# A change to a kernel

A Trainium2 kernel in raw Bass. Each change is traced through the code before it is run; then its result is given, and at the end why.

## The inputs

From the reference program:

~~~python
D_MODEL = 1024
BATCH = 1
SEQ = 256
DEPTH = 2
GRID_W = 64
CTX_LEN = 256
QBLK = 128
ROPE_THETA = 10000.0
EPS = 1e-6
NEG = -1e30
DH = 64
N_BRANCH = 4
BR_WIDTH = 8 * DH
H_A = 8
Q_LORA = 256
KV_LORA = 128
NOPE_A = 64
ROPE_A = 32
V_A = 64
H_B = 8
KV_B = 2
WINDOW = 128
H_C = 8
KH_MAX = 8
KW = 16
H_D = 8
KV_D = 2
D_FF = 256 * (-(-8 * D_MODEL // (3 * 256)))
MOD_CHUNKS = 6
IN_SPLITS = (
    ('a_cq', Q_LORA), ('a_ckv', KV_LORA), ('a_kr', ROPE_A),
    ('b_q', H_B * DH), ('b_k', KV_B * DH), ('b_v', KV_B * DH),
    ('c_q', H_C * DH), ('c_k', H_C * DH), ('c_v', H_C * DH),
    ('d_q', H_D * DH), ('d_k', KV_D * DH), ('d_v', KV_D * DH),
    ('gate', N_BRANCH * D_MODEL),
)
IN_COLS = sum(w for _, w in IN_SPLITS)
kernel_name = 'hybrid_gated_mixer_dit'
_drawn_inputs = setup_inputs
def setup_inputs(seed: int = 0) -> dict:
    key = jax.random.key(seed)
    ks = jax.random.split(key, 23)
    f32 = jnp.float32
    def nrm(k, shape, std):
        return jax.random.normal(k, shape, f32) * std
    def gain(k, n):
        return 1.0 + 0.05 * jax.random.normal(k, (DEPTH, n), f32)
    L = DEPTH
    return {
        'x': nrm(ks[0], (BATCH, SEQ, D_MODEL), 1.0),
        'c': nrm(ks[1], (BATCH, D_MODEL), 1.0),
        'ctx': nrm(ks[2], (BATCH, CTX_LEN, D_MODEL), 1.0),
        'c_ctx': nrm(ks[3], (D_MODEL,), 1.0),
        'w_mod': nrm(ks[4], (L, D_MODEL, MOD_CHUNKS * D_MODEL), 0.5 * D_MODEL ** -0.5),
        'b_mod': nrm(ks[5], (L, MOD_CHUNKS * D_MODEL), 0.02),
        'g_pre_mix': gain(ks[6], D_MODEL),
        'g_post_mix': gain(ks[7], D_MODEL),
        'g_pre_ffn': gain(ks[8], D_MODEL),
        'g_post_ffn': gain(ks[9], D_MODEL),
        'w_in': nrm(ks[10], (L, D_MODEL, IN_COLS), D_MODEL ** -0.5),
        'g_a_q': gain(ks[11], Q_LORA),
        'g_a_kv': gain(ks[12], KV_LORA),
        'w_a_uq': nrm(ks[13], (L, Q_LORA, H_A * (NOPE_A + ROPE_A)), Q_LORA ** -0.5),
        'w_a_ukv': nrm(ks[14], (L, KV_LORA, H_A * (NOPE_A + V_A)), KV_LORA ** -0.5),
        'sink_b': nrm(ks[15], (L, H_B), 0.5),
        'rpb_c': nrm(ks[16], (L, H_C, 2 * KH_MAX - 1, 2 * KW - 1), 0.2),
        'g_d_q': gain(ks[17], DH),
        'g_d_k': gain(ks[18], DH),
        'w_branch': nrm(ks[19], (L, N_BRANCH, BR_WIDTH, D_MODEL), BR_WIDTH ** -0.5),
        'w_out': nrm(ks[20], (L, D_MODEL, D_MODEL), D_MODEL ** -0.5),
        'w_ffn_in': nrm(ks[21], (L, D_MODEL, 2 * D_FF), D_MODEL ** -0.5),
        'w_ffn_out': nrm(ks[22], (L, D_FF, D_MODEL), D_FF ** -0.5),
    }
def setup_inputs(seed=0):
    import zlib
    import numpy as np
    out = dict(_drawn_inputs(seed))
    spreads = {}
    factors = {'g_pre_mix': 3.043,
     'g_post_ffn': 2.845,
     'g_a_q': 8.0,
     'g_a_kv': 4.893,
     'sink_b': 64.0,
     'rpb_c': 6.678,
     'g_d_q': 8.0,
     'g_d_k': 8.0}
    for name, (base, spread) in spreads.items():
        noise = np.random.default_rng([zlib.crc32(name.encode()), seed]).standard_normal(out[name].shape)
        drawn = base * np.exp(spread * noise) if base else spread * noise
        out[name] = jnp.asarray(drawn.astype(out[name].dtype))
    for name, factor in factors.items():
        out[name] = (out[name] * factor).astype(out[name].dtype)
    return out
~~~

## The kernel

This version passes the check below. Parts that the changes do not touch are left out, as marked.

~~~python
from contextlib import ExitStack
import math
import numpy as np
import concourse.bass as bass
from concourse import mybir
ALU = mybir.AluOpType
ACT = mybir.ActivationFunctionType
F32 = mybir.dt.float32
F32R = mybir.dt.float32r
AX_X = mybir.AxisListType.X
P = 128
DEPTH, D, SEQ, CTX, DFF, DH = 2, 1024, 256, 256, 2816, 64
NTOK = SEQ + CTX
KT = D // P
GRID = 64
KWIN = 16
# ... lines 17 to 35 left out
SET_PLACES = {('A', 9): (0, 0, 0, 0, 0, .45, .5, .5, .7), ('B', 7): (0, .1, .2, .35, .35, .6, .7),
              ('B', 20): (-.3, -.3, -.3, -.3, -.3, 0, 0, 0, 0, 0, 0, .34, .34, .4, .4, .4, .67, .67, .67, .67),
              ('D', 9): (0, .1, .2, .3, .3, .45, .55, .75, .8),
              ('D', 24): (-.2, -.2, -.2, -.2, -.2, 0, 0, 0, 0, 0, 0, .17, .17, .34, .34, .4, .4, .5, .51, .51, .76, .76, .76, .84)}
AT_START = (3, 4)
GATES = ((((0, AT_START[0], KT), (1, 0, 4)), ((1, 4, KT),), ((2, 0, KT),), ((3, 0, KT),)),
         (((0, AT_START[1], KT), (1, 0, KT)), ((2, 0, KT),), (), ((3, 0, KT),)))
AHEAD = 4
HALF = D // 2
WARM = 26
# ... lines 46 to 51 stand in the diff
               ('cosA', 256), ('sinA', 256), ('maskC', 64), ('halves', 2), ('maskB', 512)):
    CONST[_n] = (CONST[_p][1] if CONST else 0, (CONST[_p][1] if CONST else 0) + _w)
    _p = _n
NFIRST, NKEPT, NCONST = CONST['power'][1], CONST['halves'][1], CONST['maskB'][1]
O_HI, O_LO, Q_AT, K_AT, V_AT, PT_AT = 0, 8192, 16384, 18432, 20480, 22528
ARENA = PT_AT + 4096
M_HI, M_LO = Q_AT, Q_AT + KT * NTOK
SUMS_AT = M_LO + KT * NTOK
# ... lines 60 to 64 left out
RAW_AT, P_AT, PN_AT, BT_AT = 0, 1536, 2560, 3584
FARENA = 4096
RINGS = {'acc': 3, 'raw': 3, 'rawk': 1, 'tmp': 2, 'fil': 2, 'gate0': 14, 'gate': 8, 'gate2': 8, 'Q': 2, 'K': 2, 'V': 2, 'S': 2, 'P': 2, 'Pn': 2, 'T': 1,
         'PT': 2, 'pv': 1, 'w': W_RING, 'load': L_RING, 'merge': 1, 'spare': 1, 'b3': 1, 'b4': 1, 'bias': 2, 'tab': 2, 'small': 2, 'mod': 2, 'mod1': 4, 'modf': 1}
# ... lines 69 to 76 stand in the diff
    'ysq': ('ysq_done',), 'yg': ('y_scaled',), 'ystat': ('y_mean', 'y_rstd'),
    'ysum': ('y_first',), 'hn': ('h_new',), 'hsq': ('hsq_done',), 'hsum': ('h_first',), 'hstat': ('h_mean', 'h_rstd'),
    'un_a': ('un_left',), 'un_b': ('un_right',), 'ut': ('u_turned',), 'rowput': (), 'rowget': (),
    'gmm': ('piece_used',), 'gmm_a': (), 'gmm_b': ('piece_used',),
    'stat': ('stat_sum', 'stat_mean', 'stat_rstd', 'stat_wide'),
# ... lines 82 to 85 left out
    'sc': ('scores',), 'sc2': ('scores',), 'second': ('scores',), 'mx': ('max_ready', 'negmax_ready'), 'ex': ('exp_done',),
# ... lines 87 to 159 left out
    def step(self, kind, key, **facts):
        self.steps.append((kind, key, facts))
        self.made.update((name, key) for name in SIGNALS[kind])
# ... lines 163 to 171 left out
    def gemm(self, key, pieces, src, kt_of, rows, n, frees, need=(), ring='acc'):
# ... lines 173 to 185 left out
def win_pieces(l, name, c0, cols=P, halves=None):
    starts = [OFF[name] + h * DH for h in halves] if halves else [OFF[name] + c0]
    return [dict(w='w_in', l=l, row=4 * j, nk=4, cols=cols, starts=starts) for j in range(2)]
def build_plan():
# ... lines 190 to 198 left out
        for k, ring, frees, c0, cols, n in members:
            p.take(ring, k, *frees)
            p.tile[k] = dict(group=key, ring=ring, rows=cols, n=n)
    def normed(key, l, which, side, cols, bank=None):
# ... lines 203 to 234 left out
    def begin(nm, l, which, first, nts, hooks):
# ... lines 236 to 241 left out
        def turn_in(i):
            if i < len(tiles):
                side, kt = tiles[i]
                turn(nm, side, kt, range(NTOK // P) if whole[i] else range(2 * side, 2 * side + 2))
        def scale(i):
            if i < len(tiles):
                side, kt = tiles[i]
                turned_by(nm, side, kt)
                normed((nm, side, kt), l, which, None if whole[i] else side, NTOK if whole[i] else SEQ,
                       bank=('ut', nm, side, kt))
# ... lines 252 to 260 left out
        for i in (1, 2):
            scale(i)
            turn_in(i)
            low(i - 1)
        for i, (kind, side, kt) in enumerate(parts):
            if i:
                scale(i + 2)
                turn_in(i + 2)
                low(i + 1)
            p.step(kind, (first, kt), side=side, both=both)
    p.take('acc', ('cin',), ('c_done', 0))
    p.step('cin', 0)
    nm = (0, 'pre_mix')
    def turn_in(tiles):
        for kt in tiles:
            even = kt % 2 == 0
            p.take('acc', ('xin', kt), ('xin_left' if even else 'xin_right', kt))
            p.step('xin', kt)
            p.step('xev' if even else 'xevd', kt)
    def first_rows(h, kts):
# ... lines 281 to 286 stand in the diff
    for tt in range(NTOK // P):
# ... lines 288 to 307 stand in the diff
        last = l == DEPTH - 1
        nq = SEQ if last else NTOK
        ckv, kr, cq = (l, 'ckv'), (l, 'kr'), [(l, 'cq', 0), (l, 'cq', 1)]
        nm, first = (l, 'pre_mix'), ('first', l, 'mix')
        group(first, [(ckv, 'acc', [('rawsq_ready', ckv)], QL, P, NTOK), (cq[0], 'acc', [('rawsq_ready', cq[0])], 0, P, nq),
                      (cq[1], 'spare', [('rawsq_ready', cq[1])], P, P, nq),
                      (kr, 'merge', [('raw_ready', kr)], OFF['a_kr'] - NOPE, DA, NTOK)],
              [dict(w='w_in', l=l, row=kt, nk=1, cols=OFF['b_q'], starts=[0]) for kt in range(KT)],
              nm)
        if l == 0:
            for kt in range(KT + 1):
                if kt < KT and kt != 4:
# ... lines 320 to 326 stand in the diff
                        first_columns(1)
                        normed((nm, 0, kt), 0, 0, None, NTOK)
                    p.step('gmm', (first, kt - 1), side=0, both=False)
            p.step('init', 0)
        else:
            begin(nm, l, 0, first, NTOK // P, follow)
        def proj(name, key, n, c0=0, cols=P, halves=None, frees=(), need=None):
            return p.gemm(key, win_pieces(l, name, c0, cols, halves), 'U', lambda j: range(4 * j, 4 * j + 4), cols, n,
                          frees, need or {})
        units = [('A', h, [h]) for h in range(8)] + [('B', j, [j, j + 4]) for j in range(4)] \
            + [('C', j, [2 * j, 2 * j + 1]) for j in range(4)] + [('D', j, [j, j + 4]) for j in range(4)]
# ... lines 338 to 353 left out
        def pieces_then(make, cost, count=2):
# ... lines 355 to 359 left out
        def chain(key, kind, n, make, ring, gen, free, rows=P, g=None):
# ... lines 361 to 367 left out
            def stat():
# ... lines 369 to 390 left out
        def v_chain(key, gen, free, wide, make=None):
# ... lines 392 to 519 left out
        class Filler:
# ... lines 521 to 532 left out
            def half(self):
# ... lines 534 to 835 left out
    for kind, key, _ in S:
        if kind in ('mm', 'mm_a', 'gmm', 'gmm_a', 'ym', 'ym_a') and key not in p.used:
            p.used.add(key)
            use.append(key)
    for key in use:
# ... lines 841 to 866 left out
        for i, key in enumerate(keys):
# ... lines 868 to 876 left out
def build(nc, x, c, ctx, c_ctx, w_mod, b_mod, g_pre_mix, g_post_mix, g_pre_ffn, g_post_ffn, w_in, g_a_q, g_a_kv,
# ... lines 878 to 881 left out
    count, total = {}, {}
    for kind, key, f in steps:
# ... lines 884 to 887 left out
    for what, key in plan.loads:
# ... lines 889 to 899 left out
    with ExitStack() as es:
        def sb(name, shape, dt=F32):
            return es.enter_context(nc.sbuf_tensor(name, shape, dt))
        sem = {name: es.enter_context(nc.semaphore(name)) for name in total}
        load_sem = [es.enter_context(nc.semaphore(f"load{k}")) for k in range(L_RING)]
        mod_load = [es.enter_context(nc.semaphore(f"mod_load{k}")) for k in range(RINGS['mod1'])]
        mod0_load = [[es.enter_context(nc.semaphore(f"mod0_load{h}{k}")) for k in range(KT)] for h in range(2)]
        s_first = es.enter_context(nc.semaphore("s_first"))
        s_c = es.enter_context(nc.semaphore("s_c"))
        s_const = es.enter_context(nc.semaphore("s_const"))
        s_rows = es.enter_context(nc.semaphore("s_rows"))
        s_x = [es.enter_context(nc.semaphore(f"s_x{i}")) for i in range(2)]
        s_init = es.enter_context(nc.semaphore("s_init"))
        s_tab = [es.enter_context(nc.semaphore(f"s_tab{k}")) for k in range(2)]
        s_out = es.enter_context(nc.semaphore("s_out"))
        s_back = es.enter_context(nc.semaphore("s_back"))
        s_put = [[es.enter_context(nc.semaphore(f"s_put{l}{g}")) for g in range(2)] for l in range(DEPTH)]
        s_get = [[es.enter_context(nc.semaphore(f"s_get{l}{g}")) for g in range(2)] for l in range(DEPTH)]
        gain_kept = nc.dram_tensor("gain_kept", (DEPTH, 2, 2, D), F32).ap()
        x_rows = [x.rearrange("b (t p) d -> p (b t) d", p=P), ctx.rearrange("b (t p) d -> p (b t) d", p=P)]
        H = sb("H", [P, NTOK // P, D])
        U = [sb(f"U{a}", [P, KT, NTOK], F32R) for a in ('hi', 'lo')]
# ... lines 922 to 927 stand in the diff
                ('under1', [P, 2 * QUARTER + BIAS]), ('mod_place1', [P, 2, MOD_COLS]), ('merge_sum1', [P, 4, NTOK]),
                ('under2', [P, PT_AT - 8 * QUARTER]),
                ('mod_ring1', [P, RINGS['mod1'], 2, MOD_COLS]), ('gain_rows', [P, 2, D]))]
# ... lines 931 to 934 left out
        Y = sb("Y", [P, FARENA])
# ... lines 936 to 942 left out
        C = sb("C", [P, NKEPT])
# ... lines 944 to 946 left out
        rows = flat[:, 0:DEPTH * P].rearrange("p (l c) -> p l c", l=DEPTH)
        crows = flat[0:16, DEPTH * P:(DEPTH + 3) * P].rearrange("p (l c) -> p l c", l=3)
        mod_sums1 = flat[:, 0:2 * MOD_COLS].rearrange("p (s m) -> p s m", s=2)
        par = sb("par", [P, DEPTH, ROWS])
        sc = sb("sc", [P, 2, KT])
        mod = sb("mod", [P, DEPTH, 48, 2])
        coef = sb("coef", [P, DEPTH, 4, KT, 2])
        sink = sb("sink", [P, DEPTH, 8])
        sink8 = sb("sink8", [P, DEPTH, 8])
        stat = sb("stat", [P, 6, 8])
# ... lines 957 to 960 left out
        bank = [es.enter_context(nc.psum_tensor(f"bank{i}", [P, 512], F32)) for i in range(8)]
        def const(name, rows_=P):
            return C[0:rows_, CONST[name][0]:CONST[name][1]]
# ... lines 964 to 992 left out
        pv_bank, mod0_bank = bank[7], bank[4]
# ... lines 994 to 1077 left out
        def v_places(key, f, part):
            w = f['wide']
            dst = staged('V', f['dst'], part).rearrange("p (t w) -> p t w", t=4)[:, :, 0:w]
            return dst, acc(('vtr', key))[:, 0:4 * w].rearrange("p (t w) -> p t w", t=4)
        def pt_places(it, part):
            if it[2] == 'x':
                q0 = it[3] * P
                return pt(it[:3], part)[:, :, q0:q0 + P], t_bank(it)[:, :].rearrange("p (k q) -> p k q", k=4)
            dst = pt(it[:3], part)[:, 0:2, :].rearrange("p k (t q) -> p k t q", t=2)
            return dst, t_bank(it)[:, :].rearrange("p (t k q) -> p k t q", t=2, k=2)
        def v_column(u, h):
            return {'A': 0, 'B': h // 4 * DH, 'C': h % 2 * DH, 'D': h // 4 * DH}[u[1]]
        def o_places(g):
            u, h, side = g
            i = 'ABCD'.index(u[1]) % 2 * 4 + h // 2
            r0 = h % 2 * DH
            t0 = 0 if side == 'x' else SEQ
            return (o_tile(0, i)[r0:r0 + DH, t0:t0 + SEQ], pv_bank[0:DH, 0:SEQ], o_tile(1, i)[r0:r0 + DH, t0:t0 + SEQ])
        block = es.enter_context(nc.Block())
        @block.sync
        def _(sp):
            def first_mod(h):
# ... lines 1100 to 1108 stand in the diff
                if what == 'consts':
                    sp.dma_start(C[:, NFIRST:], consts[:, NFIRST:NKEPT]).then_inc(s_const, 16)
                    sp.dma_start(mask_place, consts[:, NKEPT:]).then_inc(s_const, 16)
                    continue
                if what == 'back':
                    for dt in (2 * key, 2 * key + 1):
                        sp.wait_ge(sem['gate_mul'], count['gate_mul', (0, dt, 3)])
                    sp.dma_start(H[:, key, :], x_rows[key // 2][:, key % 2, :]).then_inc(s_back, 16)
                    continue
                if what == 'mod':
                    (l, ch), j = key
                    for name, k_ in plan.freed['mod1' if l else 'mod', key]:
                        sp.wait_ge(sem[name], count[name, k_])
                    if key in plan.mod_after:
                        _, name, k_ = plan.mod_after[key]
                        sp.wait_ge(sem[name], count[name, k_])
                    sp.dma_start(mod_w(key),
# ... lines 1126 to 1129 left out
                for name, k_ in plan.freed['load', key]:
                    sp.wait_ge(sem[name], count[name, k_])
# ... lines 1132 to 1138 left out
                elif pc['w'] == 'ukv':
                    h = pc['h']
                    sp.dma_start(dst, w_a_ukv[l, :, h * P:(h + 1) * P]).then_inc(done, 16)
# ... lines 1142 to 1149 left out
            for tt in range(SEQ // P):
                for dh in range(2):
                    sp.wait_ge(sem['h_new'], count['h_new', ((DEPTH - 1, 'post_ffn'), tt, dh)])
                    sp.dma_start(out[0, tt * P:(tt + 1) * P, dh * HALF:(dh + 1) * HALF], htok(tt, dh)).then_inc(s_out, 16)
            sp.wait_ge(s_out, 16 * 2 * (SEQ // P))
        n_rows = 16 * DEPTH * 12
        @block.gpsimd
        def _(pool):
            for kind, key, f in steps:
                if kind in ('stat', 'mstat'):
# ... lines 1160 to 1163 left out
                    if count['stat_rstd', key] == 1:
                        pool.wait_ge(s_first, 16)
                    pool.tensor_tensor(stat[:, 1, 0:m], stat[:, 0, 0:m], const('power')[:, 0:m],
                                       ALU.pow).then_inc(sem['stat_rstd'], 1)
                elif kind in ('ystat', 'hstat'):
# ... lines 1169 to 1171 left out
                    pool.tensor_tensor(row_stat[:, at + 2, tt:tt + 1], row_stat[:, at + 1, tt:tt + 1],
                                       const('power')[:, 0:1], ALU.pow).then_inc(sem[a + '_rstd'], 1)
                elif kind == 'rope':
                    r = f['rows']
                    pool.wait_ge(sem['rotated'], count['rotated', key])
                    pool.tensor_tensor(raw(key)[0:r, 0:SEQ], raw(key)[0:r, 0:SEQ], const('cos' + f['t'], r),
                                       ALU.mult).then_inc(sem['rope_cos'], 1)
# ... lines 1179 to 1184 left out
                elif kind == 'den':
# ... lines 1186 to 1190 left out
                    pool.tensor_tensor(prob('Pn', key).rearrange("p (m k) -> p m k", m=m),
                                       prob('P', key).rearrange("p (m k) -> p m k", m=m),
                                       small[:, plan.slot['small', key], 10:10 + m].unsqueeze(2).to_broadcast([P, m, w]),
                                       ALU.mult).then_inc(sem['prob_ready'], 1)
# ... lines 1195 to 1203 left out
                elif kind == 'gacc':
# ... lines 1205 to 1211 left out
                    pool.tensor_tensor(a, a, fil[:, plan.slot['fil', ('gate', key)], 0:f['n']],
                                       ALU.add).then_inc(sem['gate_acc'], 1)
                elif kind == 'fh':
                    n = f['n']
                    pool.wait_ge(sem['ffn_h'], count['ffn_h', key])
                    pool.wait_ge(sem['hid_hi'], count['hid_hi', key])
                    pool.tensor_tensor(operand('hid', 1, key[1], n), fil[:, plan.slot['fil', ('ffn', key)], 0:n],
                                       operand('hid', 0, key[1], n).bitcast(F32),
# ... lines 1220 to 1248 stand in the diff
                    act.activation(mask_r[:, :], mask_place, ACT.Copy).then_inc(s_init, 1)
                elif kind == 'xev':
                    act.wait_ge(sem['xin_turned'], count['xin_turned', key])
                    act.activation(x_tile(key), acc(('xin', key))[:, :], ACT.Copy).then_inc(sem['xin_left'], 1)
                elif kind == 'split':
# ... lines 1254 to 1257 left out
                    act.activation(w_ring[:, plan.slot['w', key], 0, 0:sz], load_ring[:, plan.slot['load', key], 0:sz],
                                   ACT.Copy).then_inc(sem['w_hi'], 1)
                elif kind == 'xsq':
# ... lines 1261 to 1263 left out
                    act.activation(fil[:, :, :].rearrange("p a b -> p (a b)"), H[:, key, :], ACT.Square,
                                   accum_out=stat[:, 5, key:key + 1]).then_inc(sem['x_squares'], 1)
                elif kind == 'un0':
                    act.wait_ge(sem['stat_rstd'], count['stat_rstd', (0, 'pre_mix')])
                    act.activation(Y[:, key * D:(key + 1) * D], H[:, key, :], ACT.Copy,
                                   scale=stat[:, 1, key:key + 1]).then_inc(sem['x_normed'], 1)
# ... lines 1270 to 1290 left out
                elif kind == 'rowget':
# ... lines 1292 to 1295 left out
                    for side in range(f['sides']):
                        act.dma_start(gain_rows[:, side, :],
                                      gain_kept[l, g, side:side + 1, :].to_broadcast([P, D])).then_inc(s_get[l][g], 16)
                elif kind == 'apA':
                    nm, side, kt = key
                    k2 = ('ap', key)
                    if (f['l'], f['which']) == (0, 0):
                        act.wait_ge(sem['coef0_ready'], count['coef0_ready', kt // 4])
# ... lines 1304 to 1322 left out
                    act.activation(U[0][:, kt, to:to + f['cols']], u[:, 0:f['cols']], ACT.Copy).then_inc(sem['ap_hi'], 1)
                elif kind in ('evac', 'evacsq'):
# ... lines 1325 to 1328 left out
                    if kind == 'evac':
                        for name, k_ in plan.freed.get(('raw', key), ()):
                            act.wait_ge(sem[name], count[name, k_])
                        act.activation(raw(key)[r0:r1, 0:n], src, ACT.Copy).then_inc(sem['raw_ready'], 1)
# ... lines 1333 to 1341 left out
                elif kind == 'vs':
# ... lines 1343 to 1346 left out
                    act.activation(dst, src, ACT.Copy).then_inc(sem['v_hi'], 1)
                elif kind == 'tab':
# ... lines 1349 to 1352 left out
                    act.wait_ge(sem['par_done'], count['par_done', DEPTH - 1])
                    act.dma_start(tab[:, k], bias_rows[l, 2 * j + i]).then_inc(s_tab[k], 16)
                elif kind == 'bias':
# ... lines 1356 to 1362 left out
                    act.activation(bias_r(u, i, 0), Y[:, BT_AT:BT_AT + 384], ACT.Copy).then_inc(sem['bias_hi'], 1)
# ... lines 1364 to 1376 left out
                elif kind == 'trs':
# ... lines 1378 to 1381 left out
                    act.activation(dst, src, ACT.Copy).then_inc(sem['pt_hi'], 1)
                elif kind == 'ov':
# ... lines 1384 to 1388 left out
                    act.activation(dst, src, ACT.Copy).then_inc(sem['o_hi'], 1)
# ... lines 1390 to 1409 left out
                elif kind == 'fh':
                    n = f['n']
                    act.wait_ge(sem['ffn_h'], count['ffn_h', key])
                    act.activation(operand('hid', 0, key[1], n), fil[:, plan.slot['fil', ('ffn', key)], 0:n],
                                   ACT.Copy).then_inc(sem['hid_hi'], 1)
        @block.vector
        def _(dve):
            for kind, key, f in steps:
                if kind == 'cin':
                    dve.wait_ge(sem['c_sig'], count['c_sig', key])
                    dve.tensor_tensor(crows[:, 2, :], crows[:, 0, :], crows[:, 1, :], ALU.mult)\
                        .then_inc(sem['c_silu'], 1)
# ... lines 1422 to 1438 stand in the diff
                    for part, name in ((1, 'mod0_scale'), (0, 'mod0_shift')):
                        c0 = KT * part + 4 * key
                        dve.tensor_tensor(mod[:, 0, c0:c0 + 4, :],
                                          mod0_bank[:, 2 * c0:2 * c0 + 8].rearrange("p (c s) -> p c s", s=2),
                                          par[:, 0, c0:c0 + 4].unsqueeze(2).to_broadcast([P, 4, 2]),
                                          ALU.add).then_inc(sem[name], 1)
                elif kind == 'coef0':
                    k0 = 4 * key
                    dve.wait_ge(sem['mod0_scale'], count['mod0_scale', key])
                    dve.wait_ge(sem['mod0_shift'], count['mod0_shift', key])
                    dve.scalar_tensor_tensor(out=coef[:, 0, 0, k0:k0 + 4, :], in0=mod[:, 0, KT + k0:KT + k0 + 4, :], scalar=1.0,
                                             in1=par[:, 0, 48 + k0:52 + k0].unsqueeze(2).to_broadcast([P, 4, 2]),
                                             op0=ALU.add, op1=ALU.mult).then_inc(sem['coef0_ready'], 1)
                elif kind == 'init':
                    dve.wait_ge(s_rows, n_rows)
                    dve.wait_ge(s_const, 32)
                    dve.tensor_scalar(sink8[:, :, :], sink[:, :, :], float(DH) ** 0.5, None, ALU.mult)\
# ... lines 1456 to 1468 left out
                elif kind == 'modw':
# ... lines 1470 to 1474 left out
                    for i in range(2):
# ... lines 1476 to 1478 left out
                        for side in range(f['sides']):
                            w, a = mod_w(key)[:, i, :], mod_sum((l, ch), side)
                            by = sc[:, side, kt:kt + 1]
# ... lines 1482 to 1487 left out
                elif kind == 'modadd':
                    l, _ = key
                    c0, c1, ns = f['first'], f['first'] + f['chunks'], f['sides']
# ... lines 1491 to 1493 left out
                    dve.tensor_tensor(mod[:, l, c0:c1, 0:ns],
                                      sums[:, 0:2 * (c1 - c0)].rearrange("p (c s) -> p c s", s=2)[:, :, 0:ns],
                                      par[:, l, c0:c1].unsqueeze(2).to_broadcast([P, c1 - c0, ns]),
                                      ALU.add).then_inc(sem['mod_ready'], 1)
# ... lines 1498 to 1512 left out
                elif kind in ('stat', 'mstat'):
# ... lines 1514 to 1518 left out
                        dve.wait_ge(sem[f['after'][0]], count[f['after']])
                        sums = stat[:, 5, :]
                    if count['stat_mean', key] > 1:
                        dve.wait_ge(sem['stat_rstd'], count['stat_rstd', key] - 1)
                    dve.tensor_scalar(stat[:, 0, 0:m], sums[:, 0:m], 1.0 / f['dim'], EPS, ALU.mult,
                                      ALU.add).then_inc(sem['stat_mean'], 1)
                    if kind == 'stat':
                        dve.wait_ge(sem['stat_rstd'], count['stat_rstd', key])
# ... lines 1527 to 1529 left out
                        dve.tensor_copy(wide[:, 0:f['n']].rearrange("p (m w) -> p m w", w=w),
                                        stat[:, 1, 0:m].unsqueeze(2).to_broadcast([P, m, w])).then_inc(sem['stat_wide'], 1)
# ... lines 1532 to 1540 left out
                elif kind == 'ysum':
                    nmo, tt = key
                    dve.wait_ge(sem['ysq_done'], count['ysq_done', (nmo, 0, tt)])
                    dve.tensor_scalar(row_stat[:, 0, tt:tt + 1], y_sums[:, 0, tt:tt + 1], 1.0 / D, EPS, ALU.mult,
                                      ALU.add).then_inc(sem['y_first'], 1)
                elif kind == 'ystat':
# ... lines 1547 to 1549 left out
                    dve.scalar_tensor_tensor(out=row_stat[:, 1, tt:tt + 1], in0=y_sums[:, 1, tt:tt + 1], scalar=1.0 / D,
                                             in1=row_stat[:, 0, tt:tt + 1], op0=ALU.mult,
                                             op1=ALU.add).then_inc(sem['y_mean'], 1)
                elif kind == 'hn':
# ... lines 1554 to 1558 left out
                    dve.scalar_tensor_tensor(out=htok(tt, dh), in0=ytok(tt, dh), scalar=row_stat[:, 2, tt:tt + 1],
                                             in1=htok(tt, dh), op0=ALU.mult, op1=ALU.add).then_inc(sem['h_new'], 1)
                elif kind == 'hsum':
                    nmo, tt = key
                    dve.wait_ge(sem['hsq_done'], count['hsq_done', (nmo, tt, 0)])
                    dve.tensor_scalar(row_stat[:, 3, tt:tt + 1], h_sums[:, 0, tt:tt + 1], 1.0 / D, EPS, ALU.mult,
                                      ALU.add).then_inc(sem['h_first'], 1)
                elif kind == 'hstat':
# ... lines 1567 to 1569 left out
                    dve.scalar_tensor_tensor(out=row_stat[:, 4, tt:tt + 1], in0=h_sums[:, 1, tt:tt + 1], scalar=1.0 / D,
                                             in1=row_stat[:, 3, tt:tt + 1], op0=ALU.mult,
                                             op1=ALU.add).then_inc(sem['h_mean'], 1)
                elif kind in ('un_a', 'un_b'):
# ... lines 1574 to 1576 left out
                    dve.tensor_scalar(ytok(tt, dh), htok(tt, dh), row_stat[:, 5, tt:tt + 1], None,
                                      ALU.mult).then_inc(sem[name], 1)
# ... lines 1579 to 1584 left out
                elif kind == 'gn':
# ... lines 1586 to 1589 left out
                    dve.scalar_tensor_tensor(out=raw(key)[:, 0:n], in0=raw(key)[:, 0:n], scalar=par[:, l, col:col + 1],
                                             in1=acc(('bc', f['bc']))[:, 0:n], op0=ALU.mult,
                                             op1=ALU.mult).then_inc(sem['normed'], 1)
                elif kind == 'rope':
# ... lines 1594 to 1598 left out
                    dve.tensor_tensor(t, acc(('rot', key))[0:r, 0:SEQ], const('sin' + f['t'], r),
                                      ALU.mult).then_inc(sem['rope_sin'], 1)
# ... lines 1601 to 1615 left out
                elif kind == 'bias':
# ... lines 1617 to 1621 left out
                    dve.scalar_tensor_tensor(
# ... lines 1623 to 1625 left out
                        op1=ALU.add).then_inc(sem['bias_full'], 1)
                elif kind == 'mx':
# ... lines 1628 to 1637 left out
                    if u[1] == 'B':
                        dve.tensor_scalar(sm[:, 2:2 + m], sm[:, 0:m], sink8[:, u[0], h:h + 1], -scale_of(key), ALU.max,
                                          ALU.mult).then_inc(sem['negmax_ready'], 1)
                    else:
                        dve.tensor_scalar(sm[:, 2:2 + m], sm[:, 0:m], -scale_of(key), None,
                                          ALU.mult).then_inc(sem['negmax_ready'], 1)
# ... lines 1644 to 1667 left out
                elif kind == 'gmul':
# ... lines 1669 to 1678 left out
                    dve.scalar_tensor_tensor(out=dst, in0=gate_tile(key)[:, 0:n], scalar=1.0,
                                             in1=acc(('up', key))[:, 0:n], op0=ALU.add,
                                             op1=ALU.mult).then_inc(sem['gate_mul'], 1)
# ... lines 1682 to 1688 left out
                elif kind == 'fsig':
# ... lines 1690 to 1692 left out
                    dve.tensor_tensor(t, t, acc(('fa', key))[:, 0:n], ALU.mult).then_inc(sem['ffn_silu'], 1)
                elif kind == 'fh':
# ... lines 1695 to 1699 left out
                    dve.tensor_tensor(fil[:, plan.slot['fil', ('ffn', key)], 0:n],
                                      tmp[:, plan.slot['tmp', ('ffn', key)], 0:n], acc(('fb', key))[:, 0:n],
                                      ALU.mult).then_inc(sem['ffn_h'], 1)
        @block.tensor
        def _(pe):
            pe.wait_ge(s_first, 16)
# ... lines 1706 to 1709 left out
            for kind, key, f in steps:
                if kind == 'cin':
                    pe.wait_ge(sem['c_silu'], count['c_silu', key])
                    pe.transpose(acc(('cin',))[:, 0:16], crows[:, 2, :], ident[0:16, 0:16]).then_inc(sem['c_turned'], 1)
                elif kind == 'par':
                    for name, k_ in plan.freed['acc', ('par', key)]:
                        pe.wait_ge(sem[name], count[name, k_])
                    pe.wait_ge(s_rows, n_rows)
# ... lines 1718 to 1725 stand in the diff
                        at = tt * D + key * P
                        ins = pe.transpose(acc(('xin', key))[:, tt * P:(tt + 1) * P], Y[:, at:at + P], ident)
                    ins.then_inc(sem['xin_turned'], 1)
                elif kind in ('mm', 'mm_a', 'mm_b'):
                    t, j = key
                    g = tile[t]
                    m, n = g['rows'], g['n']
# ... lines 1733 to 1742 left out
                    half = (len(kts) + 1) // 2
                    run = {'mm': range(len(kts)), 'mm_a': range(half), 'mm_b': range(half, len(kts))}[kind]
# ... lines 1745 to 1748 left out
                    if kind != 'mm_a':
                        ins.then_inc(sem['piece_used'], 1)
                elif kind == 'mod0':
                    h, kt = key
# ... lines 1753 to 1767 stand in the diff
                    ins.then_inc(sem['mod0_sum'], 1)
                elif kind == 'modsum':
                    for name, k_ in plan.freed['modf' if key[0] else 'acc', ('mod', key)]:
                        pe.wait_ge(sem[name], count[name, k_])
                    pe.wait_ge(sem['mod_acc'], count['mod_acc', (key, KT // 2 - 1)])
                    for c0 in range(MOD_COLS // P):
                        for side in range(f['sides']):
                            ins = pe.matmul(mod_bank(key)[:, 2 * c0 + side:2 * c0 + side + 1],
                                            mod_sum(key, side)[:, c0 * P:(c0 + 1) * P], const('ones'), start=True,
                                            stop=True, skip_group_check=True)
                    ins.then_inc(sem['mod_sum'], 1)
                elif kind == 'init':
                    pe.wait_ge(s_init, 3)
                elif kind == 'stat':
                    nh = f['nh']
                    for name, k_ in plan.freed['acc', ('stat', key)]:
# ... lines 1784 to 1787 left out
                    ones = const('ones') if nh == 1 else const('halves')
# ... lines 1789 to 1827 left out
                elif kind in ('gmm', 'gmm_a', 'gmm_b'):
# ... lines 1829 to 1840 left out
                    for part in parts:
                        pe.wait_ge(sem['ap_hi'], count['ap_hi', (nm, part, kt)])
# ... lines 1843 to 1849 left out
                    for part in parts:
                        pe.wait_ge(sem['ap_lo'], count['ap_lo', (nm, part, kt)])
# ... lines 1852 to 1939 left out
                elif kind == 'pv':
# ... lines 1941 to 1947 left out
                    c0 = v_column(u, h)
# ... lines 1949 to 1954 left out
def constant_table():
# ... lines 1956 to 1959 left out
    def rope(d, rows_):
        half = d // 2
# ... lines 1962 to 1987 left out
    c0 = np.clip(qc - KWIN // 2, 0, GRID - KWIN)
# ... lines 1989 to 2021 left out
~~~

## The check

Each version is built for the chip and then run in the instruction-level simulator with its race detector on. The run must end, and the outputs must be finite and agree with the reference within bounds. A version can fail by a data race, a semaphore race, a deadlock, NaN or inf, wrong values, a read of memory that it has not written, or a refusal by the build. The simulator fills memory that was never written with NaN and refuses most reads of bytes that still belong to an earlier tile. The race detector takes semaphore waits and drains, with what follows from them, as order. Queue order serves between TensorE's matmuls and transposes, except in the row-tile case below; on another engine it does not order a compute instruction's write after an earlier compute instruction's read, whatever the distance. It also counts as data races, when nothing orders them, two engines on one PSUM bank and 32-partition quadrant, reads included; two matmuls from different row tiles of one tiling mode into one bank and quadrant; and two Pool instructions in which different Q7 cores both read or both write the same 16 partitions, the cores being counted from each operand's start partition. A wait on an engine's compute instruction covers its earlier compute instructions. Most reads of SBUF or PSUM bytes last written under another tensor's name are refused, padding included.

## Change 1, to the kernel above

~~~diff
--- before.py
+++ after.py
@@ -46,6 +46,7 @@
 MOD_COLS = 256
 MOD0 = 16 * P
 MOD0_BANKS = ((5, 6), (3, 7))
+MOD0_DVE = 3 * P
 ROWS = 85
 CONST = {}
 for _n, _w in (('ident', 128), ('ones', 1), ('power', 8), ('rotB', 128), ('rotA', 128), ('cosB', 256), ('sinB', 256),
@@ -69,8 +70,8 @@
 SIGNALS = {
     'xin': ('xin_turned',), 'cin': ('c_sig', 'c_silu', 'c_turned', 'c_done'),
     'par': ('par_turned', 'par_done'), 'mm': ('piece_used',), 'mm_a': (), 'mm_b': ('piece_used',), 'split': ('w_hi',),
-    'mod0': ('mod0_pe',), 'mod0row': ('mod0_row_act', 'mod0_row_dve'), 'mod0turn': ('mod0_sum',), 'init': (),
-    'mod0add': ('mod0_shift', 'mod0_scale'), 'coef0': ('coef0_ready',), 'xev': ('xin_left',), 'xevd': ('xin_right',), 'un0d': ('x_normed_dve',),
+    'mod0': ('mod0_dve', 'mod0_pe'), 'mod0row': ('mod0_row',), 'mod0sum': (), 'mod0turn': ('mod0_sum',), 'init': (),
+    'mod0add': ('mod0_shift', 'mod0_scale'), 'coef0': ('coef0_ready',), 'xev': ('xin_left',), 'xevd': ('xin_right',),
     'modw': ('mod_first', 'mod_acc'), 'modsum': ('mod_sum',), 'modadd': ('mod_ready',), 'coef': ('coef_ready',),
     'xsq': ('x_squares',), 'mstat': ('stat_mean', 'stat_rstd'), 'un0': ('x_normed',),
     'ym': ('piece_used',), 'ym_a': (), 'ym_b': ('piece_used',), 'yend': ('y_done',), 'warm': (),
@@ -281,6 +282,7 @@
         for kt in kts:
             p.step('mod0', (h, kt))
     def first_columns(h):
+        p.step('mod0sum', h)
         p.step('mod0turn', h)
         p.step('mod0add', h)
         p.step('coef0', h)
@@ -288,20 +290,18 @@
         p.step('xsq', tt)
     p.step('mstat', nm, nh=1, dim=D, n=NTOK, after=('x_squares', NTOK // P - 1))
     for tt in range(NTOK // P):
-        p.step('un0d' if tt % 2 else 'un0', tt)
-    first_rows(0, range(5))
+        p.step('un0', tt)
+    first_rows(0, range(6))
+    turn_in(range(1))
+    first_rows(0, range(6, 7))
+    turn_in(range(1, 2))
+    first_rows(0, range(7, KT))
+    p.step('mod0row', 0)
     for l in range(DEPTH):
         p.take('acc', ('par', l), ('par_done', l))
         p.step('par', l)
-    turn_in(range(2))
-    first_rows(0, range(5, 6))
-    turn_in(range(2, 4))
-    first_rows(0, range(6, KT))
-    p.step('mod0row', 0)
-    turn_in(range(4, 6))
     first_columns(0)
-    turn_in(range(6, KT))
-    first_rows(1, range(2))
+    turn_in(range(2, KT))
     mods = ModPlan(p)
     mods.enter(0, ('coef0', 'coef0_ready', 1))
     for l in range(DEPTH):
@@ -320,7 +320,7 @@
                     normed((nm, 0, kt), 0, 0, None, NTOK)
                 if kt:
                     p.step('apB', (nm, 0, kt - 1), side=None, cols=NTOK)
-                    first_rows(1, ((), (), (2, 3, 4), (5, 6, 7), (), (), (), (), ())[kt])
+                    first_rows(1, ((), (), range(4), range(4, KT), (), (), (), (), ())[kt])
                     if kt == 3:
                         p.step('mod0row', 1)
                     if kt == 4:
@@ -922,6 +922,7 @@
         with ExitStack() as start:
             mod0_w = start.enter_context(nc.sbuf_tensor("mod0_w", [P, 2, KT, 2, HALF], F32))
             mod0_rows = start.enter_context(nc.sbuf_tensor("mod0_rows", [P, 2, 2, HALF], F32))
+            mod0_acc = start.enter_context(nc.sbuf_tensor("mod0_acc", [P, 2, 2, MOD0_DVE], F32))
         with ExitStack() as over:
             parts = [over.enter_context(nc.sbuf_tensor(name, shape, F32)) for name, shape in (
                 ('under0', [P, 2 * QUARTER + BIAS]), ('mod_place0', [P, 2, MOD_COLS]), ('merge_sum0', [P, 4, NTOK]),
@@ -1100,9 +1101,24 @@
                 for k in range(KT):
                     sp.dma_start(mod0_w[:, h, k], w_mod[0, k * P:(k + 1) * P, 0:MOD0].rearrange("p (a h m) -> p a h m", a=2, h=2)[:, :, h])\
                         .then_inc(mod0_load[h][k], 16)
+            sp.dma_start(crows[0:8, 0, :], c.rearrange("b (k p) -> (b k) p", p=P)).then_inc(s_c, 16)
+            sp.dma_start(crows[8:16, 0, :], c_ctx.rearrange("(k p) -> k p", p=P)).then_inc(s_c, 16)
+            sp.dma_start(C[:, 0:NFIRST], consts[:, 0:NFIRST]).then_inc(s_first, 16)
             for i in range(2):
                 sp.dma_start(H[:, 2 * i:2 * i + 2, :], x_rows[i]).then_inc(s_x[i], 16)
             first_mod(0)
+            for l in range(DEPTH):
+                sp.dma_start(rows[0:48, l, :], b_mod[l].rearrange("(k p) -> k p", p=P)).then_inc(s_rows, 16)
+                for i, g in enumerate((g_pre_mix, g_post_mix, g_pre_ffn, g_post_ffn)):
+                    sp.dma_start(rows[48 + 8 * i:56 + 8 * i, l, :],
+                                 g[l].rearrange("(k p) -> k p", p=P)).then_inc(s_rows, 16)
+                sp.dma_start(rows[80:82, l, :], g_a_q[l].rearrange("(k p) -> k p", p=P)).then_inc(s_rows, 16)
+                sp.dma_start(rows[82:83, l, :], g_a_kv[l:l + 1, :]).then_inc(s_rows, 16)
+                for i, g in enumerate((g_d_q, g_d_k)):
+                    for half in range(2):
+                        sp.dma_start(rows[83 + i:84 + i, l, half * DH:(half + 1) * DH],
+                                     g[l:l + 1, :]).then_inc(s_rows, 16)
+                sp.dma_start(sink[:, l, :], sink_b[l:l + 1, :].to_broadcast([P, 8])).then_inc(s_rows, 16)
             for at, (what, key) in enumerate(plan.loads):
                 if at == L_RING:
                     first_mod(1)
@@ -1220,29 +1236,15 @@
                                        ALU.subtract).then_inc(sem['hid_lo'], 1)
         @block.scalar
         def _(act):
-            act.dma_start(crows[0:8, 0, :], c.rearrange("b (k p) -> (b k) p", p=P)).then_inc(s_c, 16)
-            act.dma_start(crows[8:16, 0, :], c_ctx.rearrange("(k p) -> k p", p=P)).then_inc(s_c, 16)
-            act.dma_start(C[:, 0:NFIRST], consts[:, 0:NFIRST]).then_inc(s_first, 16)
-            for l in range(DEPTH):
-                act.dma_start(rows[0:48, l, :], b_mod[l].rearrange("(k p) -> k p", p=P)).then_inc(s_rows, 16)
-                for i, g in enumerate((g_pre_mix, g_post_mix, g_pre_ffn, g_post_ffn)):
-                    act.dma_start(rows[48 + 8 * i:56 + 8 * i, l, :],
-                                 g[l].rearrange("(k p) -> k p", p=P)).then_inc(s_rows, 16)
-                act.dma_start(rows[80:82, l, :], g_a_q[l].rearrange("(k p) -> k p", p=P)).then_inc(s_rows, 16)
-                act.dma_start(rows[82:83, l, :], g_a_kv[l:l + 1, :]).then_inc(s_rows, 16)
-                for i, g in enumerate((g_d_q, g_d_k)):
-                    for half in range(2):
-                        act.dma_start(rows[83 + i:84 + i, l, half * DH:(half + 1) * DH],
-                                     g[l:l + 1, :]).then_inc(s_rows, 16)
-                act.dma_start(sink[:, l, :], sink_b[l:l + 1, :].to_broadcast([P, 8])).then_inc(s_rows, 16)
             for kind, key, f in steps:
                 if kind == 'cin':
                     act.wait_ge(s_c, 32)
                     act.activation(crows[:, 1, :], crows[:, 0, :], ACT.Sigmoid).then_inc(sem['c_sig'], 1)
                 elif kind == 'mod0row':
                     act.wait_ge(sem['mod0_pe'], count['mod0_pe', (key, KT - 1)])
-                    act.activation(mod0_rows[0:2, key, 0, :], bank[MOD0_BANKS[key][0]][0:2, :], ACT.Copy)\
-                        .then_inc(sem['mod0_row_act'], 1)
+                    act.activation(mod0_rows[0:2, key, 1, :], bank[MOD0_BANKS[key][1]][0:2, :], ACT.Copy)
+                    act.activation(mod0_rows[0:2, key, 0, MOD0_DVE:], bank[MOD0_BANKS[key][0]][0:2, MOD0_DVE:], ACT.Copy)\
+                        .then_inc(sem['mod0_row'], 1)
                 elif kind == 'init':
                     act.wait_ge(s_const, 32)
                     act.activation(ident_r[:, :], ident, ACT.Copy).then_inc(s_init, 1)
@@ -1422,17 +1424,23 @@
                     dve.wait_ge(sem['c_turned'], count['c_turned', key])
                     dve.tensor_copy(sc[:, :, :], acc(('cin',))[:, 0:16].rearrange("p (s k) -> p s k", s=2))\
                         .then_inc(sem['c_done'], 1)
-                elif kind == 'un0d':
-                    dve.wait_ge(sem['stat_rstd'], count['stat_rstd', (0, 'pre_mix')])
-                    dve.tensor_scalar(Y[:, key * D:(key + 1) * D], H[:, key, :], stat[:, 1, key:key + 1], None,
-                                      ALU.mult).then_inc(sem['x_normed_dve'], 1)
+                elif kind == 'mod0':
+                    h, kt = key
+                    dve.wait_ge(mod0_load[h][kt], 16)
+                    dve.wait_ge(sem['c_done'], 1)
+                    if kt:
+                        dve.wait_ge(sem['mod0_dve'], count['mod0_dve', key] - 1)
+                    for side in range(2):
+                        w, a = mod0_w[:, h, kt, 0, 0:MOD0_DVE], mod0_acc[:, h, side, :]
+                        by = sc[:, side, kt:kt + 1]
+                        if kt == 0:
+                            ins = dve.tensor_scalar(a, w, by, None, ALU.mult)
+                        else:
+                            ins = dve.scalar_tensor_tensor(out=a, in0=w, scalar=by, in1=a, op0=ALU.mult, op1=ALU.add)
+                    ins.then_inc(sem['mod0_dve'], 1)
                 elif kind == 'xevd':
                     dve.wait_ge(sem['xin_turned'], count['xin_turned', key])
                     dve.tensor_copy(x_tile(key), acc(('xin', key))[:, :]).then_inc(sem['xin_right'], 1)
-                elif kind == 'mod0row':
-                    dve.wait_ge(sem['mod0_pe'], count['mod0_pe', (key, KT - 1)])
-                    dve.tensor_copy(mod0_rows[0:2, key, 1, :], bank[MOD0_BANKS[key][1]][0:2, :])\
-                        .then_inc(sem['mod0_row_dve'], 1)
                 elif kind == 'mod0add':
                     dve.wait_ge(sem['par_done'], count['par_done', 0])
                     dve.wait_ge(sem['mod0_sum'], count['mod0_sum', key])
@@ -1718,8 +1726,7 @@
                     pe.transpose(acc(('par', key))[:, 0:ROWS], rows[0:ROWS, key, :], ident[0:ROWS, 0:ROWS])\
                         .then_inc(sem['par_turned'], 1)
                 elif kind == 'xin':
-                    pe.wait_ge(sem['x_normed'], NTOK // P // 2)
-                    pe.wait_ge(sem['x_normed_dve'], NTOK // P // 2)
+                    pe.wait_ge(sem['x_normed'], NTOK // P)
                     for name, k_ in plan.freed['acc', ('xin', key)]:
                         pe.wait_ge(sem[name], count[name, k_])
                     for tt in range(NTOK // P):
@@ -1753,15 +1760,21 @@
                     pe.wait_ge(mod0_load[h][kt], 16)
                     if kt == 0:
                         pe.wait_ge(sem['c_done'], 1)
-                    for part, b in enumerate(MOD0_BANKS[h]):
-                        ins = pe.matmul(bank[b][0:2, :], sc[:, :, kt], mod0_w[:, h, kt, part, :], start=kt == 0,
+                    for part, b, c0 in zip(range(2), MOD0_BANKS[h], (MOD0_DVE, 0)):
+                        ins = pe.matmul(bank[b][0:2, c0:], sc[:, :, kt], mod0_w[:, h, kt, part, c0:], start=kt == 0,
                                         stop=kt == KT - 1)
                     ins.then_inc(sem['mod0_pe'], 1)
+                elif kind == 'mod0sum':
+                    pe.wait_ge(sem['mod0_dve'], count['mod0_dve', (key, KT - 1)])
+                    for j in range(MOD0_DVE // P):
+                        for side in range(2):
+                            c0 = 2 * (4 * key + j) + side
+                            pe.matmul(mod0_bank[:, c0:c0 + 1], mod0_acc[:, key, side, j * P:(j + 1) * P], const('ones'),
+                                      start=True, stop=True, skip_group_check=True)
                 elif kind == 'mod0turn':
-                    pe.wait_ge(sem['mod0_row_act'], count['mod0_row_act', key])
-                    pe.wait_ge(sem['mod0_row_dve'], count['mod0_row_dve', key])
+                    pe.wait_ge(sem['mod0_row'], count['mod0_row', key])
                     for part in range(2):
-                        for j in range(4):
+                        for j in range(0 if part else MOD0_DVE // P, 4):
                             c0 = KT * part + 4 * key + j
                             ins = pe.transpose(mod0_bank[:, 2 * c0:2 * c0 + 2], mod0_rows[0:2, key, part, j * P:(j + 1) * P],
                                                ident[0:2, 0:2])
~~~

### Trace

1. Hunks in order.
- `MOD0_DVE = 3 * P` = 384 is new.
- SIGNALS: `mod0` gives `mod0_dve` and `mod0_pe`. `mod0row` gives one `mod0_row`. `mod0sum` gives none. `un0d` is gone.
- `first_columns` gains `mod0sum`.
- Prologue: all four `un0` go to ScalarE. `xin` 0 and 1 now precede `par`, which shifts the `acc` ring. Half 1's rows move wholly into the layer-0 loop.
- Loop: trips 2 and 3 carry rows 0..3 and 4..7.
- `mod0_acc` [P,2,2,384] joins the `start` stack.
- The c, constant and row DMAs move from the ACT queue to SP.
- ScalarE: `mod0row` reads both banks.
- VectorE: `un0d` and `mod0row` leave, `mod0` arrives.
- TensorE: `xin` waits `x_normed` 4. `mod0` narrows part 0, `mod0sum` is new, and `mod0turn` skips three transposes.

2. Are all signals produced? `mod0_dve` is incremented once per (h, kt) by VectorE, and `mod0_pe` once by TensorE. `mod0_row` is incremented once per half, by the second ScalarE copy. `x_normed` is incremented four times, and `xin` waits for `NTOK // P` = 4. No printed line still waits on `x_normed_dve`, `mod0_row_act` or `mod0_row_dve`. Counts and increments agree.

3. Do the SP DMAs keep their totals? Per layer: 1 b_mod, 4 gains, 1 a_q, 1 a_kv, 4 half rows, 1 sink, so 12. Two layers give 24 × 16 = 384 = `n_rows`. `s_c` gets two DMAs and is waited at 32; `s_first` gets one, at 16. Every shared semaphore of the moved DMAs is waited only at its full value, so mixing their completions is harmless. None of the moved DMAs sits behind a wait on SP, so the ScalarE `cin` wait can be met.

4. VectorE `mod0`, half 0. Trip kt=0 waits `mod0_load[0][0]` 16 and `c_done` 1; the latter orders its read of `sc` after the copy that filled it. Both sides use `tensor_scalar` into `mod0_acc[:,0,side,:]`, so nothing unwritten is read. Trip kt=1: count is 2, wait 1; that increment sits on side 1's instruction and covers side 0's. Trip kt=4 waits 4, trip 7 waits 7. Half 1, kt=0 has count 9 and no wait, but writes a different `h` slice. Its kt=1 waits 9. Read-after-write on this engine therefore always has a semaphore. The operands are fp32 SBUF from partition 0 with a [P,1] scalar, so they are legal and never start in different quadrants.

5. TensorE `mod0`: the zip gives (0, bank 5, 384) and (1, bank 6, 0) for half 0, and (0, 3, 384), (1, 7, 0) for half 1. Output is [2,128] or [2,512], with `sc[:, :, kt]` as [128,2] stationary. Each bank holds one accumulation group, opened at kt=0, and nothing in another group's `start` falls in those banks meanwhile. VectorE and TensorE both only read `mod0_w`.

6. `mod0row`: ScalarE waits `mod0_pe` of (h,7), which covers both banks. It copies bank 6 whole into part 1, and bank 5 columns 384:512 into part 0. `mod0turn` reads part 0 at j=3 only, which is 384:512, and part 1 at j=0..3. All those bytes are written. The uncounted first copy is covered by the second's increment. Later TensorE writes to banks 5 and 6 come after the `mod0turn` wait in its queue.

7. Do the sums land where `mod0add` reads? It reads, for part 0, columns 8·key to 8·key+7 as (c s). `mod0sum` writes 2·(4·key+j)+side for j=0..2: key 0 gives 0..5, key 1 gives 8..13. `mod0turn` part 0 fills 6,7 and 14,15; part 1 starts at 16. Complete. `mod0_acc[..., 128 columns]` against `ones` [P,1] sums over input partitions for each output column, which is the product wanted. Each result is finished in one instruction, so the has_written clearing of `start=True` costs nothing; the data stay.

8. Bank 4 conflict: can `mod0sum` of half 1 write while VectorE still reads half 0 in `mod0add`? TensorE waits `mod0_dve` of (1,7); that instruction is behind `mod0add(0)` on VectorE, and the wait covers earlier ones. Half 1's add waits `mod0_sum`, carried by the last transpose, which comes after the sum matmuls in TensorE order. Ordered. `ones` lies below `NFIRST`, waited through `s_first` by TensorE.

9. `acc` ring of three: cin 0, xin0 1, xin1 2, par0 0 (waits `c_done`), par1 1 (waits `xin_left` 0), xin2 2 (waits `xin_right` 1), xin3 0 (waits `par_done` 0), and so on. Queue cycles: ScalarE's xev 0 needs xin 0, which needs only the four earlier `un0`. VectorE's xevd 1 needs xin 1. ScalarE's `mod0row` needs mod0 (0,7), later on TensorE but not blocked by it. `mod0sum` needs earlier VectorE work. No cycle.

10. Loop trips: kt=2 queues rows 0..3, kt=3 rows 4..7 and then `mod0row` 1, kt=4 calls `first_columns(1)` before `normed` for tile 4, whose `apA` waits `coef0_ready` of 1. VectorE's new waits on `mod0_load[1]` depend on the same SP DMAs that TensorE already waits for. No new cycle appears.

11. Memory of `mod0_acc`. In floats, `mod0_w` takes 2·8·2·512 = 16384, `mod0_rows` 2048, `mod0_acc` 1536, so it sits at 18432..19967 if the stack starts at the arena. That is `K_AT` = 18432, inside `under2`. Does a K write reach it before `mod0sum(1)` has read it? K values come from TensorE projections whose last matmul is queued after `mod0sum(1)`, and a wait on one covers the earlier sum. The mod ring loads at `mod_place0` are entered after `coef0_ready` of 1, VectorE's instruction after all its `mod0` reads, so the new reader of `mod0_w` is covered also. The arena is 26624 floats, so there is no growth.

12. Where `x_tile`, `mask_place` and `flat` lie is in lines left out. An overlap of `mask_place` or `x_tile` with `mod0_acc`, or of `x_tile` with `rows` now that two evacuations precede `par`, cannot be excluded from print, nor is one shown. `H` is read by `un0` before any evacuation: `xin` waits all four.

13. Weighing: sums, indices, semaphores and bank 4 close. The riskiest new access is TensorE's read of `mod0_acc`, closed by `pe.wait_ge(sem['mod0_dve'], count['mod0_dve', (key, KT - 1)])`. The remaining risk is an unseen placement that would show as a race. The forecast is a pass.

Verdict before the run: it passes the check (chance of passing: 84 in 100).

### Result

The version passed the check. It also gave the right result on a Trainium2 chip.

## Why change 1 passed

A near version deadlocked:

~~~text
DeadlockException: Deadlock detected!
simulate(): machine quiescent with 15 timeline(s) still parked — deadlock:
  Core 0: PE waits for ACT, ACT waits for PE.
  Core 0: PE is stuck at I-14682 (Matmult, kernel.py:1737): rawsq_ready (Sem128) is 0 and must be >= 1. ACT I-3673 (Activation, kernel.py:1341) would add 1, but comes 35 instructions after I-3616, where ACT is stuck; 15 more instructions would add to it.
  Core 0: ACT is stuck at I-3616 (Activation, kernel.py:1257): xin_turned (Sem110) is 5 and must be >= 7. PE I-14685 (Matmult, kernel.py:1737) would add 1, but comes 3 instructions after I-14682, where PE is stuck; 2 more instructions would add to it.
[cut]
~~~

From that version to this one:

~~~diff
--- before.py
+++ after.py
@@ -302,6 +302,5 @@
         p.step('par', l)
     first_columns(0)
-    turn_in(range(2, 4))
-    first_rows(1, range(1))
+    turn_in(range(2, KT))
     mods = ModPlan(p)
     mods.enter(0, ('coef0', 'coef0_ready', 1))
@@ -322,8 +321,6 @@
                 if kt:
                     p.step('apB', (nm, 0, kt - 1), side=None, cols=NTOK)
-                    first_rows(1, ((), (), (1, 2, 3), (4, 5, 6), (7,), (), (), (), ())[kt])
-                    if kt in (2, 3):
-                        turn_in(range(2 * kt, 2 * kt + 2))
-                    if kt == 4:
+                    first_rows(1, ((), (), range(4), range(4, KT), (), (), (), (), ())[kt])
+                    if kt == 3:
                         p.step('mod0row', 1)
                     if kt == 4:
~~~

The easiest place to break is the three-bank `acc` ring around the first projection. In the printed order `cin`, tiles 0 and 1, `par` 0 and 1, then tiles 2 to 7 take banks before `group(first, ...)` gives two `acc` banks to `ckv` and `cq[0]`. `turn_in(range(2, KT))` stands before that group, so the ring makes an `xin` wait at most for an `xin_left`, `xin_right` or `par_done` that needs nothing from the group.

The near version turned tiles 4 to 7 inside the loop over the group's `gmm` steps. The printed takes then give `ckv` slot 1, `cq[0]` slot 2, tile 4 slot 0 and tile 5 slot 1. Through `plan.freed['acc', ('xin', key)]`, tile 5 must wait for `rawsq_ready` of `ckv`. That signal needs the later `gmm` steps, behind tile 5 on TensorE.

The message fits: `xin_turned` is 5, so tiles 0 to 4 are done. TensorE is stuck at I-14682, and I-14685, on the same source line three instructions on, would add the sixth, as the last of four transposes. ScalarE at I-3616 wants 7, which is tile 6, and its `rawsq_ready` instruction comes 35 later. The deciding rule, in-order queues plus ring release, comes from the code and the message.

The trace in hindsight. The forecast was right. Step 9 came nearest: it ran the `acc` ring correctly to tile 3, then stopped at "and so on", so the handover to `ckv` and `cq[0]`, the real risk, was never followed. Step 9 is false in "which needs only the four earlier `un0`": tile 0's transposes also stand behind `mod0` rows 0 to 5 on TensorE, which wait for `mod0_load` and `c_done`. Step 11's "inside `under2`" and its mod-ring ordering, like the placements in step 12, rest on left-out lines. The pass settles those doubts for this version: no race was reported over `mod0_acc`, `x_tile`, `rows` or `mask_place`.

To carry over. When ring-buffered work is moved across the point where an accumulation group takes slots of the same ring, list every take in order and check that no step queued before the group's last matmul reuses a slot that only the finished group frees.
